# A change to a kernel

A Trainium2 kernel in Tile for eight cores. Each change is traced through the code before it is run; then its result is given, and at the end why.

## The inputs

From the reference program:

~~~python
D_MODEL = 2048
BATCH = 1
SEQ = 512
DEPTH = 1
N_META = 16
BLOCK_Q = 128
SB_HEADS = 8
SB_HEAD_DIM = 128
SB_WIDTH = SB_HEADS * SB_HEAD_DIM
DIFF_HEADS = 8
DIFF_QK_DIM = 64
DIFF_V_DIM = 2 * DIFF_QK_DIM
DIFF_QK_WIDTH = DIFF_HEADS * 2 * DIFF_QK_DIM
DIFF_WIDTH = DIFF_HEADS * DIFF_V_DIM
MIX_WIDTH = SB_WIDTH + DIFF_WIDTH
IN_SIZES = (SB_WIDTH, SB_WIDTH, SB_WIDTH, SB_WIDTH,
            DIFF_QK_WIDTH, DIFF_QK_WIDTH, DIFF_WIDTH, DIFF_WIDTH)
IN_WIDTH = 4 * SB_WIDTH + 2 * DIFF_QK_WIDTH + 2 * DIFF_WIDTH
ROPE_THETA = 500000.0
ROT_DIM = DIFF_QK_DIM // 4
RMS_EPS = 1e-6
SUBLN_EPS = 1e-5
kernel_name = "hybrid_stickbreak_diffattn_layer"
_drawn_inputs = setup_float32
def setup_float32(seed: int = 0) -> dict:
    key = jax.random.key(0)
    ks = jax.random.split(key, 13)
    f32 = jnp.float32
    x = jax.random.normal(ks[0], (BATCH, SEQ, D_MODEL), f32)
    meta = jax.random.normal(ks[1], (N_META, D_MODEL), f32)
    norm_w = 1.0 + 0.02 * jax.random.normal(ks[2], (DEPTH, D_MODEL), f32)
    w_in = jax.random.normal(ks[3], (DEPTH, D_MODEL, IN_WIDTH), f32) * D_MODEL ** -0.5
    q_norm_w = 1.0 + 0.02 * jax.random.normal(ks[4], (DEPTH, DIFF_QK_DIM), f32)
    k_norm_w = 1.0 + 0.02 * jax.random.normal(ks[5], (DEPTH, DIFF_QK_DIM), f32)
    lambda_q1 = 0.1 * jax.random.normal(ks[6], (DEPTH, DIFF_QK_DIM), f32)
    lambda_k1 = 0.1 * jax.random.normal(ks[7], (DEPTH, DIFF_QK_DIM), f32)
    lambda_q2 = 0.1 * jax.random.normal(ks[8], (DEPTH, DIFF_QK_DIM), f32)
    lambda_k2 = 0.1 * jax.random.normal(ks[9], (DEPTH, DIFF_QK_DIM), f32)
    subln_w = 1.0 + 0.02 * jax.random.normal(ks[10], (DEPTH, DIFF_V_DIM), f32)
    w_out = jax.random.normal(ks[11], (DEPTH, MIX_WIDTH, D_MODEL), f32) * MIX_WIDTH ** -0.5
    return {"x": x, "meta": meta, "norm_w": norm_w, "w_in": w_in,
            "q_norm_w": q_norm_w, "k_norm_w": k_norm_w,
            "lambda_q1": lambda_q1, "lambda_k1": lambda_k1,
            "lambda_q2": lambda_q2, "lambda_k2": lambda_k2,
            "subln_w": subln_w, "w_out": w_out}
def setup_float32(seed=0):
    import zlib
    import numpy as np
    out = dict(_drawn_inputs(seed))
    spreads = {}
    factors = {'norm_w': 3.761,
     'q_norm_w': 8.0,
     'k_norm_w': 8.0,
     'lambda_q1': 6.971,
     'lambda_k2': 8.0,
     'subln_w': 22.897}
    for name, (base, spread) in spreads.items():
        noise = np.random.default_rng([zlib.crc32(name.encode()), seed]).standard_normal(out[name].shape)
        drawn = base * np.exp(spread * noise) if base else spread * noise
        out[name] = __import__('jax').numpy.asarray(drawn.astype(out[name].dtype))
    for name, factor in factors.items():
        out[name] = (out[name] * factor).astype(out[name].dtype)
    return out
def setup_inputs():
    return {k: jnp.asarray(v).astype(jnp.bfloat16) for k, v in setup_float32(0).items()}
~~~

## The kernel

This version passes the check below.

~~~python
import math
import ml_dtypes
import numpy as np
from concourse import mybir
import concourse.bass as bass
AF = mybir.ActivationFunctionType
ALU = mybir.AluOpType
AX = mybir.AxisListType
BF = mybir.dt.bfloat16
FH = mybir.dt.float16
F32 = mybir.dt.float32
def input_shard_spec():
    return {"w_out": (None, None, ("core_a", "core_b", "hbm"))}
def _consts():
    pos = np.arange(528, dtype=np.float64)
    inv = 500000.0 ** (-np.arange(0, 16, 2, dtype=np.float64) / 16)
    ang = pos[:, None] * inv[None, :]
    c, s = np.cos(ang), np.sin(ang)
    row = np.concatenate([c, c, -s, s], axis=1)
    tab = np.zeros((128, 5, 32), np.float32)
    for b in range(4):
        tab[:, b] = row[16 + 128 * b:16 + 128 * (b + 1)]
    tab[112:, 4] = row[:16]
    ident = np.eye(128, dtype=np.float32)
    q = np.arange(128)[:, None]
    k = np.arange(128)[None, :]
    m_sb = np.where(k < q, 0.0, -1e30).astype(np.float32)
    m_df = np.where(k <= q, 0.0, -1e30).astype(np.float32)
    sel = np.zeros((128, 128), np.float32)
    for p in range(128):
        sel[p, 112 + p // 8] = 1.0
    cst = np.concatenate([ident, m_sb, m_df, sel], axis=1)
    return tab.reshape(128, 160), cst.astype(ml_dtypes.bfloat16)
def kernel(tc, ins, outs):
    nc = tc.nc
    x, meta, w, wo, out = ins["x"], ins["meta"], ins["w_in"], ins["w_out"], outs[0]
    tab_np, cst_np = _consts()
    tab_d = nc.inline_tensor(tab_np)
    cst_d = nc.inline_tensor(cst_np)
    lam_init = 0.8 - 0.6 * math.exp(0.0)
    SEGS = [(0, 1), (4, 5), (2, 6), (3, 7)]
    with tc.sbuf_pool(name="sbuf", bufs=1) as pool, tc.sbuf_pool(name="work", bufs=2) as wk, \
            tc.psum_pool(name="pst", bufs=2) as pst, tc.psum_pool(name="psa", bufs=3) as psa, \
            tc.psum_pool(name="pss", bufs=1) as pss, tc.psum_pool(name="psm", bufs=1) as psm:
        pid = nc.sync.partition_id()
        xs = pool.tile([128, 4, 2048], BF, name="xs")
        wt = pool.tile([128, 16, 8, 128], BF, name="wt")
        mt = pool.tile([16, 2048], BF, name="mt")
        mt8 = pool.tile([128, 256], BF, name="mt8")
        cst = pool.tile([128, 512], BF, name="cst")
        ident, m_sb, m_df, sel = (cst[:, i * 128:(i + 1) * 128] for i in range(4))
        idh = pool.tile([128, 128], FH, name="idh")
        tab = pool.tile([128, 5, 2, 16], F32, name="tab")
        nwr = pool.tile([16, 128], BF, name="nwr")
        wq = pool.tile([128, 64], BF, name="wq")
        wkn = pool.tile([128, 64], BF, name="wkn")
        lv = pool.tile([128, 4, 64], BF, name="lv")
        sub = pool.tile([128, 1], BF, name="sub")
        subc = pool.tile([128, 1], F32, name="subc")
        Ss = [pool.tile([128, 17 + 128 * (b + 1)], F32, name=f"S{b}") for b in range(4)]
        wot = pool.tile([128, 16, 256], BF, name="wot")
        xres = pool.tile([128, 4, 256], BF, name="xres")
        xv = x[0].rearrange("(b p) d -> p b d", p=128)
        wv = w[0].rearrange("(k p) (s c) -> p k s c", p=128, s=8)
        nc.scalar.dma_start(out=cst[:, 0:128], in_=cst_d[:, 0:128])
        nc.scalar.dma_start(out=nwr[:], in_=ins["norm_w"][0].rearrange("(k p) -> k p", p=128))
        nc.scalar.dma_start(out=mt[:], in_=meta[:, :])
        def load_w(p, k0, k1):
            for g in SEGS[p]:
                nc.sync.dma_start(out=wt[:, k0:k1, g, :], in_=wv[:, k0:k1, g, bass.ds(pid * 128, 128)])
        def load_x(dc):
            nc.sync.dma_start(out=xs[:, :, dc * 256:(dc + 1) * 256], in_=xv[:, :, dc * 256:(dc + 1) * 256])
        load_x(0)
        load_w(0, 0, 2)
        load_x(1)
        load_w(0, 2, 4)
        load_x(2)
        load_x(3)
        load_w(0, 4, 8)
        load_x(4)
        load_x(5)
        load_w(0, 8, 12)
        load_x(6)
        load_x(7)
        load_w(0, 12, 16)
        nc.sync.dma_start(out=cst[:, 128:512], in_=cst_d[:, 128:512])
        nc.sync.dma_start(out=tab[:].rearrange("p a b c -> p (a b c)"), in_=tab_d[:, :])
        load_w(1, 0, 8)
        load_w(1, 8, 16)
        for p in (2, 3):
            for k0 in range(0, 16, 8):
                load_w(p, k0, k0 + 8)
        nc.sync.dma_start(out=xres[:], in_=xv[:, :, bass.ds(pid * 256, 256)])
        nc.sync.dma_start(out=wot[:], in_=wo[0].rearrange("(t p) c -> p t c", p=128))
        mhalf = pool.tile([128, 8], F32, name="mhalf")
        one = pool.tile([128, 1], F32, name="one")
        half = pool.tile([128, 1], F32, name="half")
        nwT = pool.tile([128, 16], F32, name="nwT")
        xTm = pool.tile([128, 16, 16], FH, name="xTm")
        mraw = pool.tile([128, 4, 128], FH, name="mraw")
        aws = [pool.tile([128, 240 + 128 * b + 16], BF, name=f"aw{b}") for b in range(4)]
        wws = [pool.tile([128, 240 + 128 * b + 16], BF, name=f"ww{b}") for b in range(4)]
        xT = pool.tile([128, 16, 512], FH, name="xT")
        ssq = pool.tile([128, 4, 3], F32, name="ssq")
        qk = pool.tile([128, 5, 5, 128], FH, name="qk")
        qkT = pool.tile([128, 5, 5, 128], FH, name="qkT")
        vv = pool.tile([128, 5, 2, 128], BF, name="vv")
        gss = pool.tile([128, 5, 4], F32, name="gss")
        rst = pool.tile([128, 5, 4], F32, name="rst")
        rr = pool.tile([128, 8], F32, name="rr")
        ms = pool.tile([128, 8], F32, name="ms")
        mss = pool.tile([128, 1], F32, name="mss")
        mssb = pool.tile([128, 1], BF, name="mssb")
        msl = pool.tile([128, 1], BF, name="msl")
        sst = pool.tile([128, 4], F32, name="sst")
        epsr = pool.tile([128, 8], F32, name="epsr")
        hr = pool.tile([128, 4], F32, name="hr")
        ls = pool.tile([128, 2], F32, name="ls")
        le = pool.tile([128, 2], F32, name="le")
        nlam = pool.tile([128, 1], F32, name="nlam")
        mps = psm.tile([128, 2, 16], F32, name="mps")
        acc1 = [psa.tile([128, 2, 256], F32, name="acc") for _ in range(2)]
        def wseg(k, p):
            a, b = SEGS[p]
            return wt[:, k, a:b + 1:(b - a), :]
        def transx(k):
            tp = pst.tile([128, 512], BF, name="tp")
            for b in range(4):
                nc.tensor.transpose(tp[:, b * 128:(b + 1) * 128], xs[:, b, k * 128:(k + 1) * 128], ident)
            nc.vector.tensor_scalar_mul(xT[:, k, :], tp[:], nwT[:, k:k + 1])
        def squares(b, i, on_act):
            sl = (slice(0, 1024), slice(1024, 1536), slice(1536, 2048))[i]
            j = wk.tile([128, 1024], BF, name="junka" if on_act else "junkd")
            j = j[:, 0:sl.stop - sl.start]
            if on_act:
                nc.scalar.activation(j, xs[:, b, sl], AF.Square, accum_out=ssq[:, b, i:i + 1])
            else:
                nc.vector.scalar_tensor_tensor(j, xs[:, b, sl], 1.0, xs[:, b, sl], ALU.mult, ALU.mult,
                                               accum_out=ssq[:, b, i:i + 1])
        ET = mybir.EngineType
        with tc.manual_schedule(engines={ET.PE, ET.Activation, ET.DVE, ET.Pool}):
            nc.scalar.preload_act_table_set("exp_and_others")
            for t_, v_ in ((mhalf, -0.5), (one, 1.0), (half, 0.5), (ms, 1.0), (gss, 1.0)):
                nc.vector.memset(t_[:], v_)
            nc.gpsimd.memset(mraw[:], 0.0)
            nc.gpsimd.dma_start(out=mt8[:], in_=meta.rearrange("t (c d) -> (t c) d", c=8))
            for tl in aws + wws:
                nc.gpsimd.memset(tl[:, 0:112], 0.0)
            for b in range(4):
                nc.gpsimd.memset(Ss[b][:, 16 + 128 * (b + 1):17 + 128 * (b + 1)], 1.0)
            nc.gpsimd.memset(qk[:, 0:4, 2, 64:128], 0.0)
            nc.gpsimd.memset(qk[:, 0:4, 4, 0:64], 0.0)
            nc.gpsimd.dma_start(out=wq[:], in_=ins["q_norm_w"][0].partition_broadcast(128))
            nc.gpsimd.dma_start(out=wkn[:], in_=ins["k_norm_w"][0].partition_broadcast(128))
            for i, n in enumerate(["lambda_q1", "lambda_k1", "lambda_q2", "lambda_k2"]):
                nc.gpsimd.dma_start(out=lv[:, i, :], in_=ins[n][0].partition_broadcast(128))
            nc.gpsimd.dma_start(out=sub[:], in_=ins["subln_w"].rearrange("o p -> p o"))
            tpn = pst.tile([128, 512], BF, name="tp")
            nc.tensor.transpose(tpn[:, 0:16], nwr[:], ident[:16, :16])
            nc.vector.tensor_copy(nwT[:], tpn[:, 0:16])
            nc.vector.tensor_copy(idh[:], ident)
            transx(0)
            tpm = pst.tile([128, 16, 16], BF, name="tp")
            for k in range(16):
                nc.tensor.transpose(tpm[:, k, :], mt[:, k * 128:(k + 1) * 128], ident[:16, :16])
            nc.vector.tensor_mul(xTm[:], tpm[:], nwT[:].unsqueeze(2).broadcast_to([128, 16, 16]))
            transx(1)
            for k in range(16):
                for b in range(4):
                    nc.tensor.matmul(acc1[b // 2][:, b % 2, :], xT[:, k, b * 128:(b + 1) * 128], wseg(k, 0),
                                     start=(k == 0 and b % 2 == 0), stop=(k == 15), skip_group_check=True)
                nc.tensor.matmul(mps[:, 0, :], wt[:, k, 1, :], xTm[:, k, :], start=(k == 0), stop=(k == 15),
                                 skip_group_check=True)
                if k < 14:
                    transx(k + 2)
                if k == 4:
                    j2 = wk.tile([128, 256], BF, name="j2")
                    nc.scalar.activation(j2[:], mt8[:], AF.Square, scale=1.0 / 16, accum_out=mss[:])
                if 5 <= k <= 8:
                    squares(k - 5, 0, True)
                if k == 10:
                    for b in range(4):
                        squares(b, 1, True)
                if k == 13:
                    for b in range(4):
                        squares(b, 2, True)
                if k == 9:
                    nc.vector.tensor_copy(mssb[:], mss[:])
                    nc.vector.tensor_sub(msl[:], mss[:], mssb[:])
                if k == 15:
                    mtp = pst.tile([128, 1], F32, name="tp")
                    nc.tensor.matmul(mtp[:], sel, mssb[:], start=True, stop=False)
                    nc.tensor.matmul(mtp[:], sel, msl[:], start=False, stop=True)
                    nc.vector.tensor_scalar(ms[:, 4:5], mtp[:], 256.0 / 2048, 1e-6, ALU.mult, ALU.add)
            nc.vector.tensor_reduce(sst[:], ssq[:], AX.X, ALU.add)
            nc.vector.tensor_scalar(ms[:, 0:4], sst[:], 1.0 / 2048, 1e-6, ALU.mult, ALU.add)
            nc.gpsimd.tensor_tensor(rr[:, 0:5], ms[:, 0:5], mhalf[:, 0:5], ALU.pow)
            nc.vector.tensor_scalar_mul(epsr[:], ms[:], 1e-6)
            nc.vector.tensor_scalar_mul(wq[:], wq[:], 0.125)
            nc.vector.tensor_scalar_mul(subc[:], sub[:], 1.0 - lam_init)
            lj = wk.tile([128, 2, 64], F32, name="lj")
            for i in range(2):
                nc.vector.scalar_tensor_tensor(lj[:, i, :], lv[:, 2 * i, :], 1.0, lv[:, 2 * i + 1, :], ALU.mult,
                                               ALU.mult, accum_out=ls[:, i:i + 1])
            nc.scalar.activation(le[:], ls[:], AF.Exp)
            nc.vector.tensor_sub(nlam[:], le[:, 1:2], le[:, 0:1])
            nc.vector.tensor_scalar_add(nlam[:], nlam[:], -lam_init)
            nc.vector.tensor_scalar_mul(hr[:], rr[:, 0:4], 0.5)
            for b in range(4):
                src = acc1[b // 2][:, b % 2, :].rearrange("p (s c) -> p s c", s=2)
                if b < 2:
                    nc.scalar.activation(qk[:, b, 0:2, :], src, AF.Copy, scale=rr[:, b:b + 1])
                else:
                    nc.vector.tensor_scalar_mul(qk[:, b, 0:2, :], src, rr[:, b:b + 1])
        acc = {}
        def proj(key, p, b, k0, k1):
            if k0 == 0:
                acc[key] = psa.tile([128, 256], F32, name="acc")
            for k in range(k0, k1):
                nc.tensor.matmul(acc[key][:], xT[:, k, b * 128:(b + 1) * 128], wseg(k, p),
                                 start=(k == 0), stop=(k == 15))
        def rope(v, b, a, n):
            t1 = wk.tile([128, a, n, 16], F32, name="t1")
            t2 = wk.tile([128, a, n, 16], F32, name="t2")
            cb = tab[:, b, 0:1, :].unsqueeze(1).broadcast_to([128, a, n, 16])
            sbt = tab[:, b, 1:2, :].unsqueeze(1).broadcast_to([128, a, n, 16])
            nc.vector.tensor_mul(t1[:], v, cb)
            nc.vector.tensor_mul(t2[:, :, :, 0:8], v[:, :, :, 8:16], sbt[:, :, :, 0:8])
            nc.vector.tensor_mul(t2[:, :, :, 8:16], v[:, :, :, 0:8], sbt[:, :, :, 8:16])
            nc.vector.tensor_add(v, t1[:], t2[:])
        def diff_norm(b, src, gs):
            for g in gs:
                j = wk.tile([128, 64], F32, name="jg")
                nc.scalar.activation(j[:], src(g), AF.Square, accum_out=gss[:, b, g:g + 1])
            nc.vector.tensor_scalar(gss[:, b, :], gss[:, b, :], 1.0 / 64, epsr[:, b:b + 1], ALU.mult, ALU.add)
            nc.gpsimd.tensor_tensor(rst[:, b, gs[0]:4], gss[:, b, gs[0]:4], mhalf[:, gs[0]:4], ALU.pow)
            qkb = qk[:, b, :, :].rearrange("p s (c d) -> p (s c) d", c=2)
            SL = [4, 9, 6, 7]
            for g in gs:
                nc.vector.scalar_tensor_tensor(qkb[:, SL[g], :], src(g), rst[:, b, g:g + 1], wq[:] if g < 2 else wkn[:],
                                               ALU.mult, ALU.mult)
            if len(gs) == 4:
                rope(qkb[:, 4:10, 0:16].rearrange("p (a x) d -> p a x d", x=3)[:, :, 0:3:2, :], b, 2, 2)
            else:
                rope(qkb[:, 6:8, 0:16].unsqueeze(1), b, 1, 2)
        def M2(b, h):
            proj(("d", b), 1, b, h * 8, h * 8 + 8)
            if h == 0:
                return
            a = acc[("d", b)]
            diff_norm(b, lambda g: a[:, g * 64:(g + 1) * 64], [0, 1, 2, 3])
        def TQ(b):
            tp = pst.tile([128, 5, 128], FH, name="tp")
            for s in range(5):
                nc.tensor.transpose(tp[:, s, :], qk[:, b, s, :], idh[:])
            nc.scalar.copy(qkT[:, b, :, :], tp[:])
        def KMa():
            for k in range(16):
                nc.tensor.matmul(mps[:, 1, :], wt[:, k, 5, :], xTm[:, k, :], start=(k == 0), stop=(k == 15),
                                 skip_group_check=True)
            nc.vector.tensor_copy(mraw[:, 0:2, 112:128], mps[:])
        def KMb():
            mnp = pst.tile([128, 2, 128], FH, name="tp")
            for s in range(2):
                nc.tensor.transpose(mnp[:, s, :], mraw[:, s, :], idh[:])
            nc.scalar.activation(qk[:, 4, 1, :], mnp[:, 0, :], AF.Copy, scale=rr[:, 4:5])
            diff_norm(4, lambda g: mnp[:, 1, (g - 2) * 64:(g - 1) * 64], [2, 3])
        def KMc():
            tp = pst.tile([128, 2, 128], FH, name="tp")
            for i, s in enumerate((1, 3)):
                nc.tensor.transpose(tp[:, i, :], qk[:, 4, s, :], idh[:])
            nc.vector.tensor_copy(qkT[:, 4, 1:4:2, 112:128], tp[:, :, 112:128])
        def VMa():
            mps2 = psm.tile([128, 2, 16], F32, name="mps")
            for s in (0, 1):
                for k in range(16):
                    nc.tensor.matmul(mps2[:, s, :], wt[:, k, SEGS[2][s], :], xTm[:, k, :], start=(k == 0),
                                     stop=(k == 15), skip_group_check=True)
            nc.vector.tensor_copy(mraw[:, 2:4, 112:128], mps2[:])
        def VMb():
            mnp = pst.tile([128, 2, 128], FH, name="tp")
            for s in range(2):
                nc.tensor.transpose(mnp[:, s, :], mraw[:, 2 + s, :], idh[:])
            nc.scalar.activation(vv[:, 0, :, :], mnp[:], AF.Copy, scale=rr[:, 4:5])
        def M3(b, h):
            proj(("v", b), 2, b, h * 8, h * 8 + 8)
            if h == 1:
                nc.scalar.activation(vv[:, b + 1, :, :], acc[("v", b)][:].rearrange("p (s c) -> p s c", s=2), AF.Copy,
                                     scale=rr[:, b:b + 1])
        scn = [0]
        e5s, es, ss = {}, {}, {}
        def scores(b, qs, ks, mask):
            n = 128 * (b + 1)
            if b == 3:
                sc = pss.tile([128, 1024], F32, name=f"scw{scn[0]}", offset=0)
                o = 496
            else:
                sc = pss.tile([128, 512], F32, name=f"sc{scn[0]}", offset=2048 * (scn[0] % 2))
                o = 0
            scn[0] += 1
            lq = qkT[:, b, qs, :]
            nc.tensor.matmul(sc[:, o:o + 16], lq, qkT[:, 4, ks, 112:128], start=True, stop=(b == 3),
                             skip_group_check=True)
            nc.tensor.matmul(sc[:, o + 16:o + 16 + n], lq, qkT[:, 0:b + 1, ks, :], start=(b == 3), stop=False,
                             skip_group_check=True)
            nc.tensor.matmul(sc[:, o + n - 112:o + 16 + n], ident, mask, start=False, stop=True, skip_group_check=True)
            return sc[:, o:o + 16 + n]
        def SS(b):
            L = 16 + 128 * (b + 1)
            sc = scores(b, 0, 1, m_sb)
            t = wk.tile([128, 528], F32, name="t")
            nc.scalar.activation(t[:, 0:L], sc, AF.Tanh, scale=-0.5 / math.sqrt(128.0))
            kp = wk.tile([128, 528], F32, name="kp")
            nc.scalar.activation(kp[:, 0:L], t[:, 0:L], AF.Identity, scale=0.5, bias=half[:])
            S = Ss[b]
            nc.vector.tensor_tensor_scan(out=S[:, 0:L][:, ::-1], data0=kp[:, 0:L][:, ::-1],
                                         data1=one[:].broadcast_to([128, L]), initial=1.0,
                                         op0=ALU.mult, op1=ALU.mult)
            eng = nc.vector if b == 3 else nc.gpsimd
            eng.tensor_tensor(aws[b][:, 112:112 + L], S[:, 1:L + 1], S[:, 0:L], ALU.subtract)
        def SD(b, c):
            L = 16 + 128 * (b + 1)
            sc = scores(b, 2 + 2 * c, 3, m_df)
            mx = wk.tile([128, 1], F32, name="mx")
            nc.vector.tensor_reduce(mx[:], sc, AX.X, ALU.max, negate=True)
            e = es[b, c] = wk.tile([128, 528], BF, name=f"e{c}")
            s = ss[b, c] = wk.tile([128, 1], F32, name=f"s{c}")
            nc.scalar.activation(e[:, 0:L], sc, AF.Exp, bias=mx[:], accum_out=s[:])
            if c == 1:
                ri = wk.tile([128, 1], F32, name="ri")
                nc.vector.reciprocal(ri[:], s[:])
                cf = wk.tile([128, 1], F32, name="cf")
                nc.vector.scalar_tensor_tensor(cf[:], ss[b, 0][:], nlam[:], ri[:], ALU.mult, ALU.mult)
                nc.vector.scalar_tensor_tensor(wws[b][:, 112:112 + L], e[:, 0:L], cf[:], es[b, 0][:, 0:L],
                                               ALU.mult, ALU.add)
                e5 = e5s[b] = pool.tile([128, 1], F32, name=f"e5{b}")
                nc.vector.scalar_tensor_tensor(e5[:], ss[b, 0][:], 1e-5, ss[b, 0][:], ALU.mult, ALU.mult)
        gates = pool.tile([128, 4, 256], F32, name="gates")
        mixT = pool.tile([128, 4, 256], BF, name="mixT")
        mixall = [pool.tile([128, 8, 256], BF, name=f"mixall{b}") for b in range(4)]
        yb = pool.tile([128, 4, 256], BF, name="yb")
        yall = [pool.tile([128, 8, 256], BF, name=f"yall{b}") for b in range(4)]
        sTs, mixs = {}, {}
        def M4(b, h):
            proj(("g", b), 3, b, h * 8, h * 8 + 8)
            if h == 1:
                a = acc[("g", b)]
                tg = wk.tile([128, 256], F32, name="tg")
                nc.scalar.activation(tg[:], a[:], AF.Tanh, scale=hr[:, b:b + 1])
                nc.vector.scalar_tensor_tensor(gates[:, b, :], tg[:], 1.0, a[:], ALU.add, ALU.mult)
        def T(b):
            for vi, src in ((0, aws[b]), (1, wws[b])):
                tp = pst.tile([128, 5, 128], BF, name="tp")
                sT = sTs[b, vi] = wk.tile([128, 5, 128], BF, name=f"sT{vi}")
                n = b + 2
                for c in range(n):
                    nc.tensor.transpose(tp[:, c, :], src[:, c * 128:(c + 1) * 128], ident)
                if vi == 0:
                    nc.vector.tensor_copy(sT[:, 0:n, :], tp[:, 0:n, :])
                else:
                    nc.scalar.copy(sT[:, 0:n, :], tp[:, 0:n, :])
        def PV(b):
            n = b + 2
            o = psa.tile([128, 256], F32, name="acc")
            for vi in (1, 0):
                for c in range(n):
                    nc.tensor.matmul(o[:, vi * 128:(vi + 1) * 128], sTs[b, vi][:, c, :], vv[:, c, vi, :],
                                     start=(c == 0), stop=(c == n - 1))
            mix = mixs[b] = wk.tile([128, 256], BF, name="mix")
            jo = wk.tile([128, 128], F32, name="jo")
            os_ = wk.tile([128, 1], F32, name="os")
            nc.scalar.activation(jo[:], o[:, 128:256], AF.Square, accum_out=os_[:])
            nc.vector.scalar_tensor_tensor(mix[:, 0:128], o[:, 0:128], hr[:, b:b + 1], gates[:, b, 0:128],
                                           ALU.mult, ALU.mult)
            nc.vector.scalar_tensor_tensor(os_[:], os_[:], 1.0 / 128, e5s[b][:], ALU.mult, ALU.add)
            ro = wk.tile([128, 1], F32, name="ro")
            nc.gpsimd.tensor_tensor(ro[:], os_[:], mhalf[:, 0:1], ALU.pow)
            nc.vector.tensor_mul(ro[:], ro[:], hr[:, b:b + 1])
            nc.vector.scalar_tensor_tensor(mix[:, 128:256], o[:, 128:256], ro[:], gates[:, b, 128:256],
                                           ALU.mult, ALU.mult)
        def MT(b):
            tp = pst.tile([128, 2, 128], BF, name="tp")
            for j in range(2):
                nc.tensor.transpose(tp[:, j, :], mixs[b][:, j * 128:(j + 1) * 128], ident)
            nc.scalar.copy(mixT[:, b, 0:128], tp[:, 0, :])
            nc.vector.tensor_scalar_mul(mixT[:, b, 128:256], tp[:, 1, :], subc[:])
            cc.remote_dma_broadcast_einops(mixall[b][:], mixT[:, b, :], remote_sem=sems[b], repeat="R p f -> S p R f")
            cc.wait_inc(sems[b], 16, acquire=[mixall[b][:]])
        def O(b):
            y = psa.tile([128, 256], F32, name="acc")
            for i in range(16):
                j, r = i // 8, i % 8
                nc.tensor.matmul(y[:], mixall[b][:, r, j * 128:(j + 1) * 128], wot[:, j * 8 + r, :],
                                 start=(i == 0), stop=(i == 15))
            nc.vector.tensor_add(yb[:, b, :], y[:], xres[:, b, :])
            cc.remote_dma_broadcast_einops(yall[b][:], yb[:, b, :], remote_sem=sems[4 + b], repeat="R p f -> S p R f")
            cc.wait_inc(sems[4 + b], 16, acquire=[yall[b][:]])
        with tc.collective(replica_groups=[list(range(8))],
                           shared_outs=[t[:] for t in mixall] + [t[:] for t in yall], sems=8) as cc:
            sems = cc.sems
            with tc.manual_schedule(engines={ET.PE, ET.Pool}):
                M2(0, 0), M2(1, 0), M2(0, 1), KMa(), M2(1, 1), KMb(), M2(2, 0), M2(2, 1), TQ(0), M2(3, 0), M2(3, 1)
                TQ(1), KMc(), VMa(), M3(0, 0), TQ(2), M3(0, 1), VMb(), TQ(3), SS(3), M3(1, 0), SD(3, 0), M3(1, 1)
                SD(3, 1), M3(2, 0), SS(2), M3(2, 1), SD(2, 0), M3(3, 0), SD(2, 1), M3(3, 1), SS(1), M4(3, 0)
                SD(1, 0), T(3), M4(3, 1), SD(1, 1), PV(3), M4(2, 0), SS(0), T(2), M4(2, 1), SD(0, 0), MT(3)
                SD(0, 1), PV(2), M4(1, 0), T(1), M4(1, 1), MT(2), PV(1), O(3), M4(0, 0), T(0), M4(0, 1), MT(1)
                PV(0), O(2), MT(0), O(1), O(0)
        for b in (3, 2, 1, 0):
            nc.sync.dma_start(out=out[0, b * 128:(b + 1) * 128, :], in_=yall[b][:].rearrange("p r c -> p (r c)"))
~~~

## The check

Each version is built for the chip and then run in the instruction-level simulator with its race detector on. The run must end, and the outputs must be finite and agree with the reference within bounds. A version can fail by a data race, a semaphore race, a deadlock, NaN or inf, wrong values, a read of memory that it has not written, or a refusal by the build. The simulator fills memory that was never written with NaN and refuses most reads of bytes that still belong to an earlier tile. Tile gives a tile its slot at its first write; tiles of one tag take their slots in the order in which the code first writes them, while other ready work may be reordered; a deadlock over slots is found when the kernel is built.

## Change 1, to the kernel above

~~~diff
--- before.py
+++ after.py
@@ -29,7 +29,7 @@
     sel = np.zeros((128, 128), np.float32)
     for p in range(128):
         sel[p, 112 + p // 8] = 1.0
-    cst = np.concatenate([ident, m_sb, m_df, sel], axis=1)
+    cst = np.concatenate([ident, sel, m_sb, m_df], axis=1)
     return tab.reshape(128, 160), cst.astype(ml_dtypes.bfloat16)
 def kernel(tc, ins, outs):
     nc = tc.nc
@@ -38,7 +38,7 @@
     tab_d = nc.inline_tensor(tab_np)
     cst_d = nc.inline_tensor(cst_np)
     lam_init = 0.8 - 0.6 * math.exp(0.0)
-    SEGS = [(0, 1), (4, 5), (2, 6), (3, 7)]
+    SEGS = [(4, 5), (0, 1), (2, 6), (3, 7)]
     with tc.sbuf_pool(name="sbuf", bufs=1) as pool, tc.sbuf_pool(name="work", bufs=2) as wk, \
             tc.psum_pool(name="pst", bufs=2) as pst, tc.psum_pool(name="psa", bufs=3) as psa, \
             tc.psum_pool(name="pss", bufs=1) as pss, tc.psum_pool(name="psm", bufs=1) as psm:
@@ -48,7 +48,7 @@
         mt = pool.tile([16, 2048], BF, name="mt")
         mt8 = pool.tile([128, 256], BF, name="mt8")
         cst = pool.tile([128, 512], BF, name="cst")
-        ident, m_sb, m_df, sel = (cst[:, i * 128:(i + 1) * 128] for i in range(4))
+        ident, sel, m_sb, m_df = (cst[:, i * 128:(i + 1) * 128] for i in range(4))
         idh = pool.tile([128, 128], FH, name="idh")
         tab = pool.tile([128, 5, 2, 16], F32, name="tab")
         nwr = pool.tile([16, 128], BF, name="nwr")
@@ -62,7 +62,7 @@
         xres = pool.tile([128, 4, 256], BF, name="xres")
         xv = x[0].rearrange("(b p) d -> p b d", p=128)
         wv = w[0].rearrange("(k p) (s c) -> p k s c", p=128, s=8)
-        nc.scalar.dma_start(out=cst[:, 0:128], in_=cst_d[:, 0:128])
+        nc.scalar.dma_start(out=cst[:, 0:256], in_=cst_d[:, 0:256])
         nc.scalar.dma_start(out=nwr[:], in_=ins["norm_w"][0].rearrange("(k p) -> k p", p=128))
         nc.scalar.dma_start(out=mt[:], in_=meta[:, :])
         def load_w(p, k0, k1):
@@ -83,10 +83,11 @@
         load_x(6)
         load_x(7)
         load_w(0, 12, 16)
-        nc.sync.dma_start(out=cst[:, 128:512], in_=cst_d[:, 128:512])
+        load_w(1, 0, 8)
         nc.sync.dma_start(out=tab[:].rearrange("p a b c -> p (a b c)"), in_=tab_d[:, :])
-        load_w(1, 0, 8)
-        load_w(1, 8, 16)
+        load_w(1, 8, 12)
+        load_w(1, 12, 16)
+        nc.sync.dma_start(out=cst[:, 256:512], in_=cst_d[:, 256:512])
         for p in (2, 3):
             for k0 in range(0, 16, 8):
                 load_w(p, k0, k0 + 8)
@@ -152,9 +153,6 @@
             nc.gpsimd.memset(qk[:, 0:4, 4, 0:64], 0.0)
             nc.gpsimd.dma_start(out=wq[:], in_=ins["q_norm_w"][0].partition_broadcast(128))
             nc.gpsimd.dma_start(out=wkn[:], in_=ins["k_norm_w"][0].partition_broadcast(128))
-            for i, n in enumerate(["lambda_q1", "lambda_k1", "lambda_q2", "lambda_k2"]):
-                nc.gpsimd.dma_start(out=lv[:, i, :], in_=ins[n][0].partition_broadcast(128))
-            nc.gpsimd.dma_start(out=sub[:], in_=ins["subln_w"].rearrange("o p -> p o"))
             tpn = pst.tile([128, 512], BF, name="tp")
             nc.tensor.transpose(tpn[:, 0:16], nwr[:], ident[:16, :16])
             nc.vector.tensor_copy(nwT[:], tpn[:, 0:16])
@@ -169,49 +167,41 @@
                 for b in range(4):
                     nc.tensor.matmul(acc1[b // 2][:, b % 2, :], xT[:, k, b * 128:(b + 1) * 128], wseg(k, 0),
                                      start=(k == 0 and b % 2 == 0), stop=(k == 15), skip_group_check=True)
-                nc.tensor.matmul(mps[:, 0, :], wt[:, k, 1, :], xTm[:, k, :], start=(k == 0), stop=(k == 15),
+                nc.tensor.matmul(mps[:, 0, :], wt[:, k, 5, :], xTm[:, k, :], start=(k == 0), stop=(k == 15),
                                  skip_group_check=True)
+                if k == 13:
+                    squares(3, 2, False)
+                    nc.vector.tensor_reduce(sst[:], ssq[:], AX.X, ALU.add)
+                    nc.vector.tensor_scalar(ms[:, 0:4], sst[:], 1.0 / 2048, 1e-6, ALU.mult, ALU.add)
+                    nc.gpsimd.tensor_tensor(rr[:, 0:5], ms[:, 0:5], mhalf[:, 0:5], ALU.pow)
+                    nc.vector.tensor_scalar_mul(epsr[:], ms[:], 1e-6)
                 if k < 14:
                     transx(k + 2)
                 if k == 4:
                     j2 = wk.tile([128, 256], BF, name="j2")
                     nc.scalar.activation(j2[:], mt8[:], AF.Square, scale=1.0 / 16, accum_out=mss[:])
                 if 5 <= k <= 8:
-                    squares(k - 5, 0, True)
+                    squares(k - 5, 0, k < 8)
                 if k == 10:
                     for b in range(4):
-                        squares(b, 1, True)
+                        squares(b, 1, b < 3)
                 if k == 13:
-                    for b in range(4):
+                    for b in range(3):
                         squares(b, 2, True)
                 if k == 9:
                     nc.vector.tensor_copy(mssb[:], mss[:])
                     nc.vector.tensor_sub(msl[:], mss[:], mssb[:])
-                if k == 15:
+                if k == 10:
                     mtp = pst.tile([128, 1], F32, name="tp")
                     nc.tensor.matmul(mtp[:], sel, mssb[:], start=True, stop=False)
                     nc.tensor.matmul(mtp[:], sel, msl[:], start=False, stop=True)
                     nc.vector.tensor_scalar(ms[:, 4:5], mtp[:], 256.0 / 2048, 1e-6, ALU.mult, ALU.add)
-            nc.vector.tensor_reduce(sst[:], ssq[:], AX.X, ALU.add)
-            nc.vector.tensor_scalar(ms[:, 0:4], sst[:], 1.0 / 2048, 1e-6, ALU.mult, ALU.add)
-            nc.gpsimd.tensor_tensor(rr[:, 0:5], ms[:, 0:5], mhalf[:, 0:5], ALU.pow)
-            nc.vector.tensor_scalar_mul(epsr[:], ms[:], 1e-6)
+            nc.vector.tensor_copy(mraw[:, 1, 112:128], mps[:, 0, :])
+            for i, n in enumerate(["lambda_q1", "lambda_k1", "lambda_q2", "lambda_k2"]):
+                nc.gpsimd.dma_start(out=lv[:, i, :], in_=ins[n][0].partition_broadcast(128))
+            nc.gpsimd.dma_start(out=sub[:], in_=ins["subln_w"].rearrange("o p -> p o"))
             nc.vector.tensor_scalar_mul(wq[:], wq[:], 0.125)
-            nc.vector.tensor_scalar_mul(subc[:], sub[:], 1.0 - lam_init)
-            lj = wk.tile([128, 2, 64], F32, name="lj")
-            for i in range(2):
-                nc.vector.scalar_tensor_tensor(lj[:, i, :], lv[:, 2 * i, :], 1.0, lv[:, 2 * i + 1, :], ALU.mult,
-                                               ALU.mult, accum_out=ls[:, i:i + 1])
-            nc.scalar.activation(le[:], ls[:], AF.Exp)
-            nc.vector.tensor_sub(nlam[:], le[:, 1:2], le[:, 0:1])
-            nc.vector.tensor_scalar_add(nlam[:], nlam[:], -lam_init)
             nc.vector.tensor_scalar_mul(hr[:], rr[:, 0:4], 0.5)
-            for b in range(4):
-                src = acc1[b // 2][:, b % 2, :].rearrange("p (s c) -> p s c", s=2)
-                if b < 2:
-                    nc.scalar.activation(qk[:, b, 0:2, :], src, AF.Copy, scale=rr[:, b:b + 1])
-                else:
-                    nc.vector.tensor_scalar_mul(qk[:, b, 0:2, :], src, rr[:, b:b + 1])
         acc = {}
         def proj(key, p, b, k0, k1):
             if k0 == 0:
@@ -243,33 +233,67 @@
                 rope(qkb[:, 4:10, 0:16].rearrange("p (a x) d -> p a x d", x=3)[:, :, 0:3:2, :], b, 2, 2)
             else:
                 rope(qkb[:, 6:8, 0:16].unsqueeze(1), b, 1, 2)
-        def M2(b, h):
-            proj(("d", b), 1, b, h * 8, h * 8 + 8)
-            if h == 0:
-                return
-            a = acc[("d", b)]
+        def D(b):
+            a = acc1[b // 2][:, b % 2, :]
             diff_norm(b, lambda g: a[:, g * 64:(g + 1) * 64], [0, 1, 2, 3])
-        def TQ(b):
-            tp = pst.tile([128, 5, 128], FH, name="tp")
-            for s in range(5):
+        def consts():
+            nc.vector.tensor_scalar_mul(subc[:], sub[:], 1.0 - lam_init)
+            lj = wk.tile([128, 2, 64], F32, name="lj")
+            for i in range(2):
+                nc.vector.scalar_tensor_tensor(lj[:, i, :], lv[:, 2 * i, :], 1.0, lv[:, 2 * i + 1, :], ALU.mult,
+                                               ALU.mult, accum_out=ls[:, i:i + 1])
+            nc.scalar.activation(le[:], ls[:], AF.Exp)
+            nc.vector.tensor_sub(nlam[:], le[:, 1:2], le[:, 0:1])
+            nc.vector.tensor_scalar_add(nlam[:], nlam[:], -lam_init)
+        sacc = {}
+        def S(b, h):
+            if b == 0 and h == 0:
+                sacc[0] = psa.tile([128, 2, 256], F32, name="acc")
+            if b == 2 and h == 0:
+                sacc[1] = pss.tile([128, 2, 256], F32, name="sacc", offset=0)
+            for k in range(h * 8, h * 8 + 8):
+                nc.tensor.matmul(sacc[b // 2][:, b % 2, :], xT[:, k, b * 128:(b + 1) * 128], wseg(k, 1),
+                                 start=(k == 0 and b % 2 == 0), stop=(k == 15), skip_group_check=True)
+            if h == 1 and b % 2 == 1:
+                for c in (b - 1, b):
+                    src = sacc[b // 2][:, c % 2, :].rearrange("p (s c) -> p s c", s=2)
+                    if c % 2 == 0:
+                        nc.scalar.activation(qk[:, c, 0:2, :], src, AF.Copy, scale=rr[:, c:c + 1])
+                    else:
+                        nc.vector.tensor_scalar_mul(qk[:, c, 0:2, :], src, rr[:, c:c + 1])
+        def TD(b):
+            tp = pst.tile([128, 3, 128], FH, name="tp")
+            for s in range(3):
+                nc.tensor.transpose(tp[:, s, :], qk[:, b, 2 + s, :], idh[:])
+            if b % 2:
+                nc.scalar.copy(qkT[:, b, 2:5, :], tp[:])
+            else:
+                nc.vector.tensor_copy(qkT[:, b, 2:5, :], tp[:])
+        def TS(b):
+            tp = pst.tile([128, 2, 128], FH, name="tp")
+            for s in range(2):
                 nc.tensor.transpose(tp[:, s, :], qk[:, b, s, :], idh[:])
-            nc.scalar.copy(qkT[:, b, :, :], tp[:])
-        def KMa():
+            if b % 2 == 0:
+                nc.scalar.copy(qkT[:, b, 0:2, :], tp[:])
+            else:
+                nc.vector.tensor_copy(qkT[:, b, 0:2, :], tp[:])
+        def KDb():
+            mnp = pst.tile([128, 128], FH, name="tp")
+            nc.tensor.transpose(mnp[:], mraw[:, 1, :], idh[:])
+            diff_norm(4, lambda g: mnp[:, (g - 2) * 64:(g - 1) * 64], [2, 3])
+        def KSa():
             for k in range(16):
-                nc.tensor.matmul(mps[:, 1, :], wt[:, k, 5, :], xTm[:, k, :], start=(k == 0), stop=(k == 15),
+                nc.tensor.matmul(mps[:, 1, :], wt[:, k, 1, :], xTm[:, k, :], start=(k == 0), stop=(k == 15),
                                  skip_group_check=True)
-            nc.vector.tensor_copy(mraw[:, 0:2, 112:128], mps[:])
-        def KMb():
-            mnp = pst.tile([128, 2, 128], FH, name="tp")
-            for s in range(2):
-                nc.tensor.transpose(mnp[:, s, :], mraw[:, s, :], idh[:])
-            nc.scalar.activation(qk[:, 4, 1, :], mnp[:, 0, :], AF.Copy, scale=rr[:, 4:5])
-            diff_norm(4, lambda g: mnp[:, 1, (g - 2) * 64:(g - 1) * 64], [2, 3])
-        def KMc():
-            tp = pst.tile([128, 2, 128], FH, name="tp")
-            for i, s in enumerate((1, 3)):
-                nc.tensor.transpose(tp[:, i, :], qk[:, 4, s, :], idh[:])
-            nc.vector.tensor_copy(qkT[:, 4, 1:4:2, 112:128], tp[:, :, 112:128])
+            nc.vector.tensor_copy(mraw[:, 0, 112:128], mps[:, 1, :])
+        def KSb():
+            mnp = pst.tile([128, 128], FH, name="tp")
+            nc.tensor.transpose(mnp[:], mraw[:, 0, :], idh[:])
+            nc.scalar.activation(qk[:, 4, 1, :], mnp[:], AF.Copy, scale=rr[:, 4:5])
+        def Kc(s):
+            tp = pst.tile([128, 128], FH, name="tp")
+            nc.tensor.transpose(tp[:], qk[:, 4, s, :], idh[:])
+            nc.vector.tensor_copy(qkT[:, 4, s, 112:128], tp[:, 112:128])
         def VMa():
             mps2 = psm.tile([128, 2, 16], F32, name="mps")
             for s in (0, 1):
@@ -399,11 +423,12 @@
                            shared_outs=[t[:] for t in mixall] + [t[:] for t in yall], sems=8) as cc:
             sems = cc.sems
             with tc.manual_schedule(engines={ET.PE, ET.Pool}):
-                M2(0, 0), M2(1, 0), M2(0, 1), KMa(), M2(1, 1), KMb(), M2(2, 0), M2(2, 1), TQ(0), M2(3, 0), M2(3, 1)
-                TQ(1), KMc(), VMa(), M3(0, 0), TQ(2), M3(0, 1), VMb(), TQ(3), SS(3), M3(1, 0), SD(3, 0), M3(1, 1)
-                SD(3, 1), M3(2, 0), SS(2), M3(2, 1), SD(2, 0), M3(3, 0), SD(2, 1), M3(3, 1), SS(1), M4(3, 0)
-                SD(1, 0), T(3), M4(3, 1), SD(1, 1), PV(3), M4(2, 0), SS(0), T(2), M4(2, 1), SD(0, 0), MT(3)
-                SD(0, 1), PV(2), M4(1, 0), T(1), M4(1, 1), MT(2), PV(1), O(3), M4(0, 0), T(0), M4(0, 1), MT(1)
+                S(0, 0), D(0), S(1, 0), KDb(), D(1), S(2, 0), D(2), S(3, 0), D(3), consts()
+                S(0, 1), S(1, 1), KSa(), TD(0), Kc(3), S(2, 1), TD(1), KSb(), S(3, 1)
+                TS(0), TD(2), TS(1), Kc(1), VMa(), M3(0, 0), TS(3), TD(3), TS(2), SS(3), M3(0, 1), VMb(), SD(3, 0)
+                M3(1, 0), SD(3, 1), M3(1, 1), SS(2), M3(2, 0), SD(2, 0), M3(2, 1), SD(2, 1), M3(3, 0), SS(1), M3(3, 1)
+                SD(1, 0), M4(3, 0), T(3), SD(1, 1), M4(3, 1), PV(3), SS(0), M4(2, 0), T(2), SD(0, 0), M4(2, 1)
+                SD(0, 1), MT(3), PV(2), M4(1, 0), T(1), M4(1, 1), MT(2), PV(1), O(3), M4(0, 0), T(0), M4(0, 1), MT(1)
                 PV(0), O(2), MT(0), O(1), O(0)
         for b in (3, 2, 1, 0):
             nc.sync.dma_start(out=out[0, b * 128:(b + 1) * 128, :], in_=yall[b][:].rearrange("p r c -> p (r c)"))
~~~

### Trace

1. Hunks in order.
   - `_consts`, the `cst` slices and two DMAs: column order becomes ident, sel, m_sb, m_df; columns 0:256 load first, 256:512 later.
   - `SEGS`: phase 0 is now segments (4, 5), phase 1 is (0, 1).
   - Weight loads: phase 1 in chunks 0-8, 8-12, 12-16.
   - Pool DMAs of `lv` and `sub` move behind the k loop.
   - k loop: `mps[:, 0, :]` uses segment 5; a new block at k == 13 holds one square, the `ssq` reduce, `ms`, `rr` and `epsr`; some squares move to DVE; `mtp` moves to k == 10.
   - After the loop: copy of `mps[:, 0, :]` to `mraw[:, 1]`; the lambda work and the `qk` copies leave.
   - `M2/TQ/KMa/KMb/KMc` become `D/consts/S/TD/TS/KDb/KSa/KSb/Kc`, with `sacc` in `psa` and in `pss`.
   - A new order of the calls.

2. Constants. The host order `[ident, sel, m_sb, m_df]` equals the unpacking `ident, sel, m_sb, m_df`. The DMAs of 0:256 and 256:512 cover all 512 columns. `sel` is needed at k == 10 and now comes with the first DMA; the masks are first read in `scores`. This closes.

3. Segments. `a:b + 1:(b - a)` gives 4:6:1 and 0:2:1, two segments each. Phase 0 loads 4 and 5, which are what `wseg(k, 0)` and `wt[:, k, 5, :]` read. Phase 1 loads 0 and 1, read by `S` and `KSa`. The three chunks cover k 0 to 15. Closed.

4. `mtp` at k == 10. Does it read something late? `mssb` and `msl` are written at k == 9 from `mss`, whose Square is at k == 4. `ms[:, 4:5]` is written at k == 10, ahead of the pow on `ms[:, 0:5]` at k == 13. The tag "tp" has two slots, and each holder up to the end of the k loop is read by DVE soon after PE fills it. Closed.

5. The squares. Every element of `ssq[:, b, i]`, b = 0..3 and i = 0..2, needs a writer before the reduce. By hand:
   - k = 5, 6, 7: `squares(k - 5, 0, k < 8)` writes (0,0), (1,0), (2,0) on ACT; k = 8 writes (3,0) on DVE.
   - k = 10: `squares(b, 1, b < 3)` writes (0,1), (1,1), (2,1) on ACT and (3,1) on DVE.
   - k = 13: two separate `if k == 13` blocks exist in the body.
   All three free slices (1024, 512, 512) fit the 1024-wide junk tile.

6. Order inside trip k = 13. The first block stands right after the `mps` matmul: `squares(3, 2, False)`, which writes (3,2), then `nc.vector.tensor_reduce(sst[:], ssq[:], AX.X, ALU.add)`. Next come `transx(15)` and the tests for k == 4, 5..8 and 10. Only then comes the second block, `for b in range(3): squares(b, 2, True)`, writing (0,2), (1,2), (2,2). Is the reduce ahead of three of its twelve inputs? In code order, yes: `ssq[:, 0:3, 2]` is read by the reduce and written afterwards.

7. Could dependency tracking turn the pair round? Dependencies follow the access history as the code issues the instructions. At the reduce the known writers of `ssq` are nine squares plus (3,2). The three later ACT squares become writes after a read, so they wait for the reduce. DVE is also kept in written order here by `manual_schedule`. The order is fixed, so this is not a race: the reduce always precedes these writes.

8. Is there an earlier writer of those bytes? The memset list is `mhalf`, `one`, `half`, `ms`, `gss`; `ssq` is not in it. It is one tile of a `bufs=1` pool, under its own name, allocated once, so no earlier trip filled it. Those three columns hold the simulator's NaN fill. Then `sst[:, 0:3]` is NaN, `ms[:, 0:3]` is NaN through the multiply and add, `rr[:, 0:3]` is NaN through pow, and `epsr[:, 0:3]` as well. Nothing recomputes them: the old reduce behind the loop was removed. The late (0..2,2) squares have no reader at all.

9. Reach. `rr[:, 0:3]` scales `qk` and `vv`; `hr[:, 0:3]` is NaN through `rr[:, 0:4]`, and it scales the gates. Rows of blocks 0 to 2 are NaN, and block 3 attends to them through `vv`. The output cannot be finite.

10. Would a build fault come before? First the slots of `psa` "acc", three of them: `acc1` takes two, `sacc[0]` the third at `S(0, 0)`. The fourth holder is `M3(0, 0)`, behind `D(0)` and `D(1)`, which read the first bank. The fifth, `M3(1, 0)`, is behind the readers in `D(2)` and `D(3)`; the sixth is behind the copies from `sacc[0]` at `S(1, 1)`. All precede. No cycle is visible.

11. `sacc[1]` in `pss` at offset 0 is 2 × 256 × 4 = 2048 bytes, one bank. PSUM use: `pst` 2, `psa` 3, `pss` 2, `psm` 1, in all 8 banks. `SS(3)` takes `scw0` over 4096 bytes at offset 0; it follows `S(3, 1)` on PE, whose copies read `sacc[1]`. Closed.

12. Two groups in one bank. `S(0, 0)` starts with `start` at k = 0; `S(1, 0)` has none, and its columns 256:512 had their bits cleared by that start. The Trainium skill's PSUM page says a first matmul clears the bits of the whole bank and that a later one without the flag overwrites where the bit is clear. `S(0, 1)` and `S(1, 1)` then add. For `mps`, the start of `KSa` clears bits but not the data of `mps[:, 0, :]`, which is already finished. Closed.

13. New reads. `KDb` reads `mraw[:, 1, :]`, zeroed and then filled at 112:128; `KSb` reads `mraw[:, 0, :]` behind `KSa`. `TD` covers `qkT` 2:5 and `TS` 0:2; `Kc(3)` and `Kc(1)` fill the meta keys before `SS(3)`. `consts()` comes ahead of `SD(3, 1)`, the first call that needs `nlam`. Pool's pow takes only SBUF operands. The local `S = Ss[b]` inside `SS` does not touch the function `S`. Closed.

14. Waits among engines at k = 13: DVE's reduce needs ACT's squares of k ≤ 10, which need only `xs`; ACT's later squares wait for DVE. That runs one way, so there is no deadlock.

15. Forecast. Everything else traced closes; the reduce at k == 13 reads three columns of `ssq` that no instruction has yet written, on every schedule. Both an unwritten read and a NaN describe it. The simulator's treatment of never-written SBUF is the NaN fill, so the fault should show as NaN in `sst` and onward, with the unwritten read as the close second.

Verdict before the run: it produces NaN or inf (chance of passing: 3 in 100).

### Result

The version read memory that it had not written, or went out of bounds.

~~~text
concourse.bass_interp.WorkerFailure: Worker process crashed during simulation: 1 (exit code 1), 2 (exit code 1), 3 (exit code 1), 4 (exit code 1), 5 (exit code 1), 6 (exit code 1), 7 (exit code 1), 8 (exit code 1)
Worker 1 raised RuntimeError: Attempt to read data for sbuf tensor ssq_189 (id: 40) accessed memory that's partially uninitialized
(The other workers' errors are in this exception's `raised`, and on stderr.)
~~~

## Trying a fix

Steps 6 and 8 found this fault: the message's tensor `ssq_189` is the tile `ssq`, "partially uninitialized" at `ssq[:, 0:3, 2]`. The refused read is the early `tensor_reduce`. Writing those squares at k == 12 supplies them and keeps the early `rr`.

~~~diff
--- before.py
+++ after.py
@@ -186,5 +186,5 @@
                     for b in range(4):
                         squares(b, 1, b < 3)
-                if k == 13:
+                if k == 12:
                     for b in range(3):
                         squares(b, 2, True)
~~~

All twelve elements of `ssq` now have a writer before the reduce: four by k == 8, four at k == 10, three at k == 12, and (3,2) at k == 13. The moved squares need only `xs`, so DVE waits for ACT without a cycle. No tile is added. The remaining risk is a fault in the new projection order or the reuse of `pss` that the early stop hid; the trace found none. Chance of passing: 88 in 100.

The patched version passed the check.

The run confirms that the build, the race detector and the output bounds accept the squares at k == 12; the patched version was not run on a chip. The patch cures the fault: all twelve columns of `ssq` have a writer above the reduce. It keeps the early `rr` and the change's split of squares between ACT and DVE, and moves only three ACT squares, which now stand one trip earlier. No other place needs mending.

## Why change 1 failed

The deciding rule is the check's: most reads of bytes that nothing has written are refused, this `tensor_reduce`'s among them. Tile tracks dependencies in code order, so it makes a later write wait for an earlier read and cannot supply that read with its data. In the first kernel the reduce stood after the whole loop, below every square. A chip would be harmed as well, by the code: the sums would take whatever those bytes hold instead of the last 512 squares of three blocks (not run).

The trace in hindsight. Step 6 decided it, with step 8 showing no earlier writer. Two steps are false. Step 7: "nine squares plus (3,2)"; the earlier ones are 4 + 4 = 8, so nine counts (3,2) in. Step 15: "the fault should show as NaN in `sst` and onward"; the simulator refused the read of `ssq` itself, so the NaN of steps 8 and 9 was never reached. That step did name the unwritten read as "the close second". The patched version bears out steps 10 to 13 in the build and the simulator: no slot deadlock, no bank fault and no missing writer appeared.

To carry over. When a reduction is moved forward into a loop, count which columns of its input are written above it in code order, including a second block under the same condition further down the body.
